# A change to a kernel

A Trainium2 kernel in raw Bass. Each change is traced through the code before it is run; then its result is given, and at the end why.

## The inputs

From the reference program:

~~~python
D_MODEL = 1024
BATCH = 1
SEQ = 256
DEPTH = 2
HEAD_DIM = 64
N_HEADS_A = 4
N_HEADS_B = 4
N_HEADS_C = 4
N_HEADS_D = 4
N_KV_D = 2
DIFF_DIM = HEAD_DIM // 2
IDX_HEADS = 8
IDX_DIM = 64
TOPK_MAX = 256
WINDOW = 128
BLOCK = 128
D_FF = 4 * D_MODEL
D_PLE = 256
ROPE_THETA = 10000.0
EPS = 1e-6
NEG_INF = -1e30
MIX_WIDTH = (N_HEADS_A + N_HEADS_B + N_HEADS_C + N_HEADS_D) * HEAD_DIM
SPLIT_WIDTHS = (
    N_HEADS_A * HEAD_DIM, N_HEADS_A * HEAD_DIM, N_HEADS_A * HEAD_DIM,
    IDX_HEADS * IDX_DIM, IDX_DIM, IDX_HEADS,
    N_HEADS_B * HEAD_DIM, N_HEADS_B * HEAD_DIM, N_HEADS_B * HEAD_DIM,
    N_HEADS_B,
    N_HEADS_C * HEAD_DIM, N_HEADS_C * HEAD_DIM, N_HEADS_C * HEAD_DIM,
    N_HEADS_D * HEAD_DIM, N_KV_D * HEAD_DIM, N_KV_D * HEAD_DIM,
)
D_IN = sum(SPLIT_WIDTHS)
D_MIX = D_MODEL
A_DIM = D_MIX // 4
A_GROUPS = 4
A_CHUNK = 128
B_HEAD_DIM = 128
B_DIM = D_MIX // 2
B_HEADS = B_DIM // B_HEAD_DIM
B_CONV = 4
B_CHUNK = 64
C_HEAD_DIM = 64
C_QBLOCK = 128
def setup_inputs(seed=0):
    out = dict(first_inputs(seed))
    for name, value in second_inputs(seed + 1).items():
        if name != "x":
            out[name + "_2"] = value
    return out
def setup_inputs(seed=0):
    import zlib
    import numpy as np
    out = dict(_drawn_inputs(seed))
    spreads = {}
    factors = {'lambda_q2': 3.304,
     'a_ln_g_2': 25.028,
     'a_ln_b_2': 28.665,
     'a_bs_2': 7.547,
     'b_norm_g_2': 14.982}
    for name, (base, spread) in spreads.items():
        noise = np.random.default_rng([zlib.crc32(name.encode()), seed]).standard_normal(out[name].shape)
        drawn = base * np.exp(spread * noise) if base else spread * noise
        out[name] = __import__('jax').numpy.asarray(drawn.astype(out[name].dtype))
    for name, factor in factors.items():
        out[name] = (out[name] * factor).astype(out[name].dtype)
    return out
~~~

## The kernel

This version passes the check below. Parts that the changes do not touch are left out, as marked.

~~~python
import math
from contextlib import ExitStack
import numpy as np
import concourse.bass as bass
from concourse import mybir
F32 = mybir.dt.float32
F32R = mybir.dt.float32r
I32 = mybir.dt.int32
U32 = mybir.dt.uint32
ALU = mybir.AluOpType
ACT = mybir.ActivationFunctionType
AX_X = mybir.AxisListType.X
P = 128
D = 1024
S = 256
NTB = S // P
KT = D // P
DEPTH = 2
# ... lines 19 to 40 left out
N_TAPS = DEPTH * 4 * 12
ALPHA = (2.0 * DEPTH) ** 0.25
R = 5
# ... lines 44 to 54 left out
def consts():
# ... lines 56 to 62 left out
    half = HD // 2
# ... lines 64 to 67 left out
    put("one", np.ones((P, 1)))
# ... lines 69 to 74 left out
    for tb in range(NTB):
# ... lines 76 to 104 left out
        self.sem, self.made, self.seen = sem, 0, {}
# ... lines 106 to 108 left out
def build(nc, at, n_const, const_d, w, out_d):
# ... lines 110 to 130 left out
    xTh, xTl = xT[:, 0], xT[:, 1]
    X = sb("X", [P, NTB, D])
    XN = sb("XN", [P, NTB, D])
# ... lines 134 to 136 left out
    ARENA = sb("ARENA", [P, ARENA_N])
# ... lines 138 to 150 left out
    G = ctx.enter_context(nc.psum_tensor("G", [P, 6, 512], F32))
    T = [G[:, 4 + i, :] for i in range(2)]
    Sp = ctx.enter_context(nc.psum_tensor("Sp", [P, 2, 512], F32))
    def c(name):
        o, n = at[name]
        return C[:, o:o + n]
    ident = c("ident")
    small_at = [0]
    def small(n):
        o = small_at[0]
        small_at[0] += n
        assert small_at[0] <= 900
        return SM[:, o:o + n]
    p_bf, p_sink = small(8), small(8)
    p_lam = small(256).rearrange("p (v l d) -> p v l d", v=4, l=2)
    p_sub = small(128).rearrange("p (l d) -> p l d", l=2)
    p_alog, p_dt = small(8), small(8)
    p_bn = small(256).rearrange("p (l d) -> p l d", l=2)
    ssq, ms, rstd = small(2), small(2), small(2)
    posf = small(2)
    nmx = small(8).rearrange("p (b m) -> p b m", b=2)
# ... lines 172 to 177 stand in the diff
    gc16, kds8, eg8, bek8 = small(16), small(8), small(8), small(8)
    EGL = small(16).rearrange("p (t h c) -> p t h c", t=2, h=4)
    iws, cums = small(16).rearrange("p (t h) -> p t h", t=2), small(8).rearrange("p (t h) -> p t h", t=2)
    ea4 = small(4)
    ms8, r8 = small(8), small(8)
    bst = small(24).rearrange("p (t n) -> p t n", t=2)
    mv = small(4).rearrange("p (t n) -> p t n", t=2)
    def ar(o, n):
# ... lines 186 to 189 left out
    QKT = ar(o, 21 * S).rearrange("p (b s) -> p b s", b=21)
# ... lines 191 to 307 left out
    w_used = sig("w_used")
# ... lines 309 to 312 left out
    g_dve, g_act = sig("g_taken_dve"), sig("g_taken_act")
# ... lines 314 to 326 left out
    scores, taken = sig("scores_ready"), sig("scores_taken")
# ... lines 328 to 331 left out
    p_full, p_taken = sig("probs_transposed"), sig("probs_taken")
    c_rotated = sig("differential_heads_rotated")
# ... lines 334 to 355 left out
    n_use = {"pe": 0, "dve": 0, "act": 0}
# ... lines 357 to 391 left out
    for l in range(DEPTH):
# ... lines 393 to 400 left out
    for l in range(DEPTH):
# ... lines 402 to 409 left out
    def floats_of(use):
        return sum(m * D if c0 is None else 4 * m for _, c0, m in use)
# ... lines 412 to 416 left out
    def _(sp):
        def small_parameters():
            def load(dst, src):
                sp.dma_start(dst, src, allow_slow_non_contiguous=True).then_inc(loaded.sem, 16)
# ... lines 421 to 436 left out
        for tb in range(NTB):
            sp.dma_start(X[:, tb, :], w["x"][0, tb * P:(tb + 1) * P, :]).then_inc(x_loaded[tb].sem, 16)
        for n, use in enumerate(TILES):
# ... lines 440 to 442 left out
            if n >= R:
                sp.wait_ge(w_used.sem, n - R + 1)
            width = sum(x[2] for x in use)
            for src, c0, m in use:
                dst = slot_rows_of(ring, n % R, m) if c0 is None else slot_cols_of(ring, n % R, width)[:, :, c0:c0 + m]
                sp.dma_start(dst, src).then_inc(w_in_slot[n % R].sem, 16)
# ... lines 449 to 451 left out
        def expert(i, e):
            ds = bass.ds(e, 1)
            for j in range(UNITS_E):
                u, c0 = j % KT, HALF * (j // (2 * KT) % 2)
                sp.wait_ge(w_used.sem, i * UNITS_E + (U0 + j - KT + 1))
# ... lines 457 to 462 left out
        sp.wait_ge(w_used.sem, U0)
# ... lines 464 to 470 left out
        for q, (tb, cs) in enumerate([(0, slice(0, D)), (1, slice(0, D // 2)), (1, slice(D // 2, D))]):
# ... lines 472 to 485 left out
    UNITS = [(kind, j, tb) for tb in range(NTB) for kind, j in (("c", 0), ("c", 1), ("d", 0), ("b", 0), ("a", 0))]
    NU = len(UNITS)
# ... lines 488 to 498 left out
    def g_map(u, nk):
        h = G[:, 2 * (u % 2):2 * (u % 2) + 2, :].rearrange("p b (m s) -> p (b m) s", m=2)
        return h[:, :, 0:nk]
    QK_A = [(0, 2), (2, 2)]
    QK_I = [(4, 2), (6, 2), (8, 1)]
    QK_B = [(9, 2), (11, 2)]
    QK_C, QK_D = 13, 17
    N_CHOOSE = TOPK // 8
# ... lines 507 to 519 stand in the diff
    G_ACT = 2 * IN_N + 2 + NTB
    N_LOADED = 16 * 13
    N_ROWS = 16 * 2
    @block.tensor
    def _(pe):
        n_t, n_x, n_p = [0, 0], [0, 0], [0, 0]
        t_free = [None, None]
        made = {"dve": 0, "act": 0}
        need = [(0, 0)] * 4
        def weights():
            n = n_use["pe"]
            n_use["pe"] += 1
            pe.wait_ge(w_lo.sem, n + 1)
            return n % H, n % R
        def weights_high():
            n = n_use["pe"]
            n_use["pe"] += 1
# ... lines 537 to 549 left out
        def banks_free(banks):
# ... lines 551 to 553 left out
            if a:
                pe.wait_ge(g_act.sem, a)
# ... lines 556 to 560 left out
        def bank_free_t(i):
            if t_free[i]:
                pe.wait_ge(t_free[i][0].sem, t_free[i][1])
        def transposes(i, pairs, parts=False, act_takes=False, other=False):
            if not other:
                bank_free_t(i)
            for dst, src in pairs:
                k = src.shape[0]
                last = pe.transpose(dst, src, ident[0:k, 0:k])
            n = n_x if parts else n_p if act_takes else n_t
            n[i] += 1
            t_free[i] = (x_taken[i] if parts else p_taken if act_takes else t_taken[i], n[i])
            last.then_inc((x_full[i] if parts else p_full if act_takes else t_full[i]).sem, 1)
        def all_evacuated():
            for i in range(2):
                bank_free_t(i)
        def token_transposes(src, tb, ready):
            for i in range(2):
                ready(tb)
                transposes(i, [(T[i][:, k * P:(k + 1) * P], src[:, tb, (4 * i + k) * P:(4 * i + k + 1) * P]) for k in range(4)], parts=True)
        def cols_tile(slots, j, tb, width, bank, groups=range(4), product=product):
            bh, bl = slot_cols_of(ring_hi, slots[0], width), slot_cols_of(ring_lo, slots[1], width)
            toks = slice(tb * P, (tb + 1) * P)
            for k in groups:
                last = product(G[:, bank, 0:width], xTh[:, 4 * j + k, toks], xTl[:, 4 * j + k, toks], bh[:, k, :], bl[:, k, :],
                               j == 0 and k == 0, j == 1 and k == 3)
            return last
        def rows_tile(slots, m, ah, al, k0, n, tb, out, groups=range(4), product=product):
# ... lines 589 to 598 left out
        def lead(src, ready, part, banks_of, slots_per_half, tail, after_first=None, ahead=1):
            slots = []
            def high(j):
                if j == 0:
                    bank_free_t(0)
                if j == slots_per_half:
                    bank_free_t(1)
# ... lines 606 to 626 left out
            for j in range(LEAD):
                if j == 0:
                    bank_free_t(0)
                if j == slots_per_half:
                    bank_free_t(1)
# ... lines 632 to 640 left out
                last.then_inc(w_used.sem, 1)
# ... lines 642 to 646 left out
        def chunk_cols(width, banks, by):
            banks_free(banks)
            for j in range(2):
# ... lines 650 to 652 left out
                last.then_inc(w_used.sem, 1)
# ... lines 654 to 657 left out
        def product_rows(ah, al, n_tiles, by, behind, tail, rows_made=None):
            banks_free(range(4))
            for t in range(n_tiles - LEAD):
# ... lines 661 to 665 left out
                last.then_inc(w_used.sem, 1)
# ... lines 667 to 670 left out
            for tb in range(NTB):
                for j in range(LEAD):
# ... lines 673 to 681 left out
                    if tb:
                        last.then_inc(w_used.sem, 1)
# ... lines 684 to 686 left out
        def product_tokens(src, ready, by, tail, after_first=None):
            lead(src, ready, lambda slots, j, tb, groups, product: rows_tile(slots, 2, xTh, xTl, 2 * j, KT, tb, g_of(tb), groups, product),
                 lambda j, tb: [2 * tb, 2 * tb + 1], 2, tail, after_first)
            tokens_made(by)
        def turns(n, bank):
            for _ in range(n):
                pe.transpose(bank[:, 0:P], ident, ident)
        pe.wait_ge(c_loaded[0].sem, 16)
        for l in range(DEPTH):
# ... lines 696 to 702 left out
                turns(10, G[:, 3, :])
            first_cols(XN, xn_block, [512, 512], ("act",), NTB, ahead=2)
            sp2 = Sp[:, :, :].rearrange("p b n -> p (b n)")
            def head_source(q, tb):
                col = QK_COLS[q]
                if isinstance(col, tuple):
                    return IKD[:, {A_IK: 0, D_K: 1, D_K + 64: 2}[col[1]], tb, :]
                return PROJ[:, tb, col:col + P]
# ... lines 711 to 719 stand in the diff
                    pe.wait_ge(idx_taken.sem, len(DOTS) * l + r)
                for h in range(h0, h0 + n):
                    p0 = 64 * (h % 2)
                    last = pe.matmul(dot_map(sp2, tb, h), QKT[p0:p0 + 64, 4 + h // 2, tb * P:(tb + 1) * P], QKT[p0:p0 + 64, 8, 0:P * (tb + 1)],
                                     start=True, stop=True)
                last.then_inc(idx_s.sem, 1)
            for i in range(2, 5):
                b = 2 * (i % 2)
                banks_free([b, b + 1])
                for j in range(2):
# ... lines 730 to 732 left out
                    last.then_inc(w_used.sem, 1)
                    if (i, j) == (2, 1) and l == 0:
                        pe.wait_ge(rows_loaded.sem, N_ROWS)
                        transposes(0, [(T[0][:, 0:N_TAPS], TAPS), (T[0][:, N_TAPS:N_TAPS + 8], ABS)])
# ... lines 737 to 744 left out
                    if (i, j) == (3, 1):
                        bank_free_t(0)
# ... lines 747 to 759 left out
            def last_columns(j, tb):
                bank = Sp[:, j // 2, :] if tb else G[:, 2 - 2 * (j // 2), :]
# ... lines 762 to 764 left out
                for k in range(4):
                    kk = 4 * (j % 2) + k
                    last = product(bank[:, 0:width], xTh[:, kk, toks], xTl[:, kk, toks], bh[:, k, :], bl[:, k, :], kk == 0, kk == KT - 1)
                if tb:
                    last.then_inc(w_used.sem, 1)
# ... lines 770 to 778 left out
            def logits(u):
# ... lines 780 to 796 left out
                for n, m in enumerate(ORDER):
                    p0, qb, kb, kd = mp[m][:4]
                    if kind == "c" and n == 2:
                        last.then_inc(pe_own.sem, 1)
                        pe_own.made += 1
                        pe.wait_ge(pe_own.sem, pe_own.made)
                    last = pe.matmul(out[:, m, :], QKT[p0:p0 + kd, qb, tb * P:(tb + 1) * P], QKT[p0:p0 + kd, kb, 0:nk],
                                     start=False, stop=True, skip_group_check=True)
                last.then_inc(scores.sem, 1)
            def prob_transposes(u, kb):
                if kb == 0:
                    pe.wait_ge(probs.sem, probs.next("pe"))
# ... lines 809 to 817 stand in the diff
                for m in range(4):
                    vcol, o_ = mp[m][4:]
                    for kb in range(tb + 1):
                        for toks in HALVES:
                            last = pe.matmul(T[1][toks, o_ * 64:(o_ + 1) * 64], PT[:, kb, m, toks], PROJ[:, kb, vcol:vcol + 64],
                                             start=(kb == 0), stop=(kb == tb), skip_group_check=True)
                last.then_inc(pv_done.sem, 1)
            def output_transposes(tb, half):
                if half:
                    pe.wait_ge(cd_ready.sem, NTB * l + tb + 1)
# ... lines 828 to 834 stand in the diff
                if other:
                    half_taken.append(t_free[0])
                    t_free[0] = kept
            half_taken = []
            out_slots = []
            def out_rows(j, tb, groups=range(4)):
                if len(out_slots) == j:
                    out_slots.append(weights())
                bh, bl = slot_rows_of(ring_hi, out_slots[j][0], 2), slot_rows_of(ring_lo, out_slots[j][1], 2)
                toks = slice(tb * P, (tb + 1) * P)
                dst = G[:, 2:4, :] if tb else Sp
                for q in groups:
                    k, h = q // 2, q % 2
                    kk = (2 * j + k + 4) % KT
                    cs = slice(h * 512, (h + 1) * 512)
                    last = product(dst[:, h, :], xTh[:, kk, toks], xTl[:, kk, toks], bh[:, k, cs], bl[:, k, cs], j == 0 and k == 0, j == 3 and k == 1)
                return last
            rotated_transposes(QK_C, 0, c_rotated)
            pe.wait_ge(idx_taken.sem, len(DOTS) * (l + 1))
            last_columns(0, 1)
            banks_free(range(4))
            bank_free_t(0)
            logits(0)
            logits(1)
            rotated_transposes(QK_D, 0, d_rotated)
            last_columns(1, 1)
            bank_free_t(1)
# ... lines 862 to 897 stand in the diff
            output_transposes(1, 0)
            out_rows(1, 1).then_inc(w_used.sem, 1)
            bank_free_t(0)
            out_rows(2, 1).then_inc(w_used.sem, 1)
            out_rows(3, 1, range(1))
            token_transposes(XN, 0, xn_block)
            out_rows(3, 1, range(1, 4)).then_inc(w_used.sem, 1)
            chunk_made([0, 1], ("dve",))
            chunk_made([2, 3], ("dve",))
            def hidden(ch):
                pe.wait_ge(hb_ready.sem, hb_ready.next("pe"))
                for j in range(2):
                    transposes(j, [(T[j][:, k * 256 + tb * P:k * 256 + tb * P + P],
                                    HB[:, ch % 2, tb, (2 * j + k) * P:(2 * j + k + 1) * P]) for k in range(2) for tb in range(NTB)], parts=True)
            def hidden_bank(ch, m):
                return G[:, m, :] if ch % 2 == 0 else T[m] if m < 2 else Sp[:, m - 2, :]
            def hidden_columns(ch, j):
                slots = weights()
                bh, bl = slot_cols_of(ring_hi, slots[0], 512), slot_cols_of(ring_lo, slots[1], 512)
                for m in range(4):
                    ms_ = slice(m * P, (m + 1) * P)
                    out = hidden_bank(ch, m)
                    if j == 0 and m % 2 == 0:
                        if ch == 2:
                            banks_free([m, m + 1])
                        elif ch == 3:
                            bank_free_t(0)
                            bank_free_t(1)
                        else:
                            pe.wait_ge(h_added.sem, 2 * (N_HT * l + ch - 4) + m // 2 + 1)
                    for k in range(4):
                        kk = 4 * j + k
                        pe.matmul(out.rearrange("p (w s) -> p w s", w=2), bh[:, k, ms_], xT[:, :, kk, :], start=kk == 0, stop=False, skip_group_check=True)
                        last = pe.matmul(out[:, 0:S], bl[:, k, ms_], xTh[:, kk, :], start=False, stop=kk == KT - 1, skip_group_check=True)
                    if j == 1 and m == 1:
                        last.then_inc(h_full.sem, 1)
                last.then_inc(w_used.sem, 1)
# ... lines 935 to 942 left out
            t_free[0] = t_free[1] = (h_added, 2 * N_HT * (l + 1) - 1)
# ... lines 944 to 946 left out
            def own_embedding():
                pe.wait_ge(misc_loaded.sem, 16 * (l + 1))
                transposes(0, [(T[0][:, k * 256 + tb * P:k * 256 + tb * P + P], PLE[:, tb, k * P:(k + 1) * P])
# ... lines 950 to 953 left out
            def embed_second():
                pe.wait_ge(a2pe.sem, a2pe.next("pe"))
                last = rows_tile(embed, 2, PLETh, PLETl, 0, 2, 1, Sp)
                last.then_inc(w_used.sem, 1)
            product_tokens(X, x_block, ("act",), lambda: token_transposes(XN, 0, xn_block) if l + 1 < DEPTH else token_transposes(X, 0, x_block), embed_second)
        def dilated_logits(u):
# ... lines 960 to 963 left out
            for m in ORDER:
                p0, qb, kb, kd = mp[m][:4]
                out = (T[m // 2] if u == 0 else G[:, m // 2, :])[:, (m % 2) * nk:(m % 2 + 1) * nk]
                last = pe.matmul(out, QKT2[p0:p0 + kd, qb, u * P:(u + 1) * P], QKT2[p0:p0 + kd, kb, 0:nk], start=True, stop=True)
            last.then_inc(scores.sem, 1)
            if u == 0:
                t_free[0] = t_free[1] = (taken, taken.seen.get("pe0", 0) + 1)
            taken.next("pe0")
        def dilated_transposes(u, kb):
            if kb == 0:
                pe.wait_ge(probs.sem, probs.next("pe"))
            transposes(1, [(T[1][:, m * P:(m + 1) * P], L2[:, u, m, kb * P:(kb + 1) * P]) for m in range(4)])
        def dilated_values(u):
            bank_free_t(1)
# ... lines 978 to 984 left out
        for l in range(DEPTH):
            def chunk_dots(bank, q0):
                for i in range(8):
                    tb, h = i // 4, i % 4
                    for rows in HALVES:
                        toks = slice(tb * P + rows.start, tb * P + rows.stop)
                        last = pe.matmul(bank[rows, i * CHUNK:(i + 1) * CHUNK], CV[:, 4 + h, toks], CV[:, q0 + h, toks], start=True, stop=True,
# ... lines 992 to 995 left out
            for q, i in enumerate(SEQ2):
                n0, n1 = IN2_CHUNKS[i]
                b = 2 * (q % 2)
                if 1 <= i <= 3:
                    banks_free([b, b + 1])
                    out = G[:, b:b + 2, :].rearrange("p b (m s) -> p (b m) s", m=2)
                    for j in range(2):
                        sh, sl = weights()
                        wh, wl = slot_cols_of(ring_hi, sh, 512), slot_cols_of(ring_lo, sl, 512)
                        for m in range(4):
                            ms_ = slice(m * P, (m + 1) * P)
                            for k in range(4):
                                first = j == 0 and k == 0
                                last = product(out[:, m, :], wh[:, k, ms_], wl[:, k, ms_], xTh[:, 4 * j + k, :], xTl[:, 4 * j + k, :],
                                               first and m % 2 == 0, j == 1 and k == 3, skip_group_check=True)
                        last.then_inc(w_used.sem, 1)
# ... lines 1012 to 1014 left out
                if i == 5:
                    pe.wait_ge(misc_loaded.sem, 16 * (DEPTH + l + 1))
                    transposes(0, [(T[0][:, g * P:(g + 1) * P], WSA[:, g, :]) for g in range(4)])
                if i == 2:
                    pe.wait_ge(d2pe.sem, d2pe.next("pe"))
                    bank_free_t(0)
                    for tb in range(NTB):
                        pe.matmul(T[0][:, tb * 4:tb * 4 + 4], c("chunk_upper"), GL[:, tb, :], start=True, stop=True)
                    for tb in range(NTB):
                        last = pe.matmul(T[0][:, 8 + tb * 4:12 + tb * 4], c("chunk_ones"), GL[:, tb, :], start=True, stop=True)
                    n_t[0] += 1
                    t_free[0] = (t_taken[0], n_t[0])
# ... lines 1027 to 1032 left out
                    bank_free_t(1)
                    for tb in range(NTB):
                        for h in range(H2):
                            for rows in HALVES:
                                last = pe.matmul(T[1][rows, (4 * tb + h) * CHUNK:(4 * tb + h + 1) * CHUNK], BETA[:, tb, h:h + 1].to_broadcast([P, CHUNK]),
                                                 ident[:, rows], start=True, stop=True, skip_group_check=True)
                    last.then_inc(pe2d.sem, 1)
                    t_free[1] = (beta_taken, l + 1)
                if i == 1:
                    bank_free_t(1)
# ... lines 1043 to 1054 left out
                if i == 6:
                    pe.wait_ge(d2pe.sem, d2pe.next("pe"))
                    bank_free_t(0)
                    chunk_dots(T[0], 4).then_inc(pe2d.sem, 1)
                    t_free[0] = (kk_taken, l + 1)
# ... lines 1060 to 1070 left out
            bank_free_t(1)
            chunk_dots(T[1], 0).then_inc(pe2d.sem, 1)
            t_free[1] = (kq_taken, l + 1)
            for lv in range(1, LEVELS):
# ... lines 1075 to 1095 left out
                if lv <= NTB:
                    tb = lv - 1
                    transposes(0, [(T[0][:, h * P:(h + 1) * P], CV[:, 4 + h, tb * P:(tb + 1) * P]) for h in range(H2)])
# ... lines 1099 to 1109 left out
            pe.wait_ge(taken.sem, taken.seen["pe0"])
# ... lines 1111 to 1243 left out
        def expert_pe(i, first=False):
            def columns_e(j):
# ... lines 1246 to 1250 left out
                last.then_inc(w_used.sem, 1)
# ... lines 1252 to 1257 left out
            def down_e(hf, c0, c1):
                hi8, lo8 = (a[:, :, :].rearrange("p u n -> p (u n)") for a in (e_hi, e_lo))
                for c_ in range(c0, c1):
# ... lines 1261 to 1266 left out
                    if (o_ + 512) // HALF > o_ // HALF:
                        last.then_inc(w_used.sem, 1)
            if first:
# ... lines 1270 to 1272 left out
            for j in range(4 * KT):
                if first and j == 4:
# ... lines 1275 to 1280 left out
                if j == 3 and not first:
                    pe.wait_ge(m_y.sem, i)
                    scatter(0)
                if j == KT - 1 and not first:
                    pe.wait_ge(m_acc.sem, 2 * i + 2)
                    scatter(1)
                if first and j == KT:
                    token_of_slot(1)
                if j == KT + 4:
                    if not first:
# ... lines 1291 to 1322 left out
    def _(act):
# ... lines 1324 to 1326 left out
        def high_parts(upto):
            while n_hi[0] < min(upto, U0):
# ... lines 1329 to 1333 left out
                if n >= H:
                    act.wait_ge(w_used.sem, n - H + 1)
                nc.scalar.activation(ring_hi[:, n % H, 0:m], ring[:, n % R, 0:m], ACT.Copy).then_inc(w_hi.sem, 1)
        def met(n, ahead=H - 1):
            n_use["act"] += n
            high_parts(n_use["act"] + ahead)
        def full(n, ahead=H - 1):
            met(n, ahead)
            act.wait_ge(w_used.sem, n_use["act"])
# ... lines 1343 to 1345 left out
        def evac(dst):
            t1()
            n = dst.free_size()
            nc.scalar.activation(dst, T[1][:, 0:n].rearrange("p (k s) -> p k s", k=dst.shape[1]), ACT.Copy).then_inc(t_taken[1].sem, 1)
        def high_evac(i, dst, bank=None):
            n_x[i] += 1
            act.wait_ge(x_full[i].sem, n_x[i])
            nc.scalar.activation(dst, (T[i] if bank is None else bank)[:, :].rearrange("p (k s) -> p k s", k=dst.shape[1]), ACT.Copy).then_inc(x_hi[i].sem, 1)
        def high_evac_half(dst):
            high_evac(0, dst)
        def block_evac(tb):
            for i in range(2):
                high_evac(i, xTh[:, 4 * i:4 * i + 4, tb * P:(tb + 1) * P])
# ... lines 1359 to 1363 left out
        def block_sum(tb):
            if tb == 0:
                act.wait_ge(g_half.sem, g_half.next("act"))
            else:
                act.wait_ge(w_used.sem, n_use["act"])
        def mean_square_of_product(tb, src=G):
# ... lines 1370 to 1385 left out
        def heads_evac(dst, bank=T[0]):
            act.wait_ge(p_full.sem, p_full.next("act"))
            n = dst.free_size()
            nc.scalar.activation(dst, bank[:, 0:n].rearrange("p (k s) -> p k s", k=dst.shape[1]), ACT.Copy).then_inc(p_taken.sem, 1)
        def exps(u):
            kind, j, tb = UNITS[u]
            nk = P * (tb + 1)
            act.wait_ge(maxed.sem, maxed.next("act"))
            if kind == "d":
                nc.scalar.activation(esk[:, u % 2, :], esk[:, u % 2, :], ACT.Exp)
            for m in range(4):
                last = nc.scalar.activation(PROBS[:, u % 2, m, 0:nk], g_map(u, nk)[:, m, :], ACT.Exp, scale=SCALE[kind],
                                            bias=nmx[:, u % 2, m:m + 1], accum_out=rsum[:, u % 2, m:m + 1])
            last.then_inc(probs.sem, 1)
        for l in range(DEPTH):
            if l == 0:
# ... lines 1402 to 1404 left out
                high_evac(0, xTh[:, 0:4, 0:P])
                high_parts(1)
                high_evac(1, xTh[:, 4:8, 0:P])
# ... lines 1408 to 1412 left out
            def columns_taken(i, tb, src):
                c0 = 0
                for n0, n1 in IN_CHUNKS[i]:
                    last = nc.scalar.activation(PROJ[:, tb, n0:n1], src[:, c0:c0 + n1 - n0], ACT.Copy)
                    c0 += n1 - n0
                last.then_inc(g_act.sem, 1)
# ... lines 1419 to 1434 left out
            for i in range(5):
                full(1)
                if i == 3:
                    heads_evac(QKT[:, 8:9, :])
                    evac(QKT[:, 9:11, :])
                if i == 4:
                    heads_evac(QKT[:, 0:2, :])
                    evac(QKT[:, 2:4, :])
                    dots_taken(1)
                full(1)
                for tb in range(NTB):
                    columns_taken(i, tb, G[:, 2 * (i % 2) + tb, :])
                if i == 2 and l == 0:
                    act.wait_ge(d2a.sem, d2a.next("act"))
                    nc.scalar.activation(RWh, RW[:, :, :], ACT.Copy)
                    nc.scalar.activation(lamt, lamt, ACT.Exp).then_inc(a2d.sem, 1)
                if i == 2:
                    heads_evac(QKT[:, 4:6, :])
                    evac(QKT[:, 6:8, :])
# ... lines 1454 to 1456 left out
            heads_evac(QKT[:, 11:13, :])
            met(0, LEAD)
            dots_taken(2)
            act.wait_ge(d2a.sem, d2a.next("act"))
            step(act, nc.scalar.activation(GL[:, :, :], GL[:, :, :], ACT.Abs), astep)
            step(act, nc.scalar.activation(GL[:, :, :], GL[:, :, :], ACT.Exp, scale=-1.0), astep)
            nc.scalar.activation(GL[:, :, :], GL[:, :, :], ACT.Ln, bias=c("one")).then_inc(a2d.sem, 1)
            act.wait_ge(in_half.sem, 2 * l + 1)
            columns_taken(5, 0, G[:, 2, :])
# ... lines 1466 to 1480 stand in the diff
                    high_evac_half(xTh[:, 0:4, 0:P])
# ... lines 1482 to 1492 stand in the diff
                    columns_taken(6, 1, Sp[:, 1, :])
            def mixed(tb):
                mean_square_of_product(tb, G if tb else Sp)
                if tb == 0:
                    high_evac_half(xTh[:, 0:4, P:2 * P])
                    met(0, 1)
            normed_in(4, mixed)
            n_up = n_use["act"]
            def hidden_side(ch):
                for m in range(2):
                    if m == 0:
                        act.wait_ge(h_full.sem, N_HT * l + ch - 1)
                    else:
                        act.wait_ge(w_used.sem, n_up + 2 * (ch + 1))
# ... lines 1507 to 1512 left out
            for ch in range(9):
                if ch < 2:
                    full(2)
                    b = 2 * (ch % 2)
                    nc.scalar.activation(HB[:, ch % 2, :, :], G[:, b:b + 2, :], ACT.Relu).then_inc(g_act.sem, 1)
# ... lines 1518 to 1521 left out
                if ch in (1, 2):
                    for j in range(2):
                        high_evac(j, hTh[:, 4 * ch - 4 + 2 * j:4 * ch - 2 + 2 * j, :])
# ... lines 1525 to 1529 left out
            high_evac(0, PLETh[:, :, :])
# ... lines 1531 to 1539 left out
            act.wait_ge(w_used.sem, n_use["act"])
# ... lines 1541 to 1543 left out
            def gate(tb):
                block_sum(tb)
                nc.scalar.activation(XN[:, tb, :], G[:, 2 * tb:2 * tb + 2, :].rearrange("p b n -> p (b n)"), ACT.Sigmoid).then_inc(g_act.sem, 1)
                if tb == 0 and l + 1 < DEPTH:
                    met(0, 1)
            if l + 1 < DEPTH:
# ... lines 1550 to 1557 left out
        for l in range(DEPTH):
            met(0, LEAD)
            block_evac(1)
            def norms(o_):
# ... lines 1562 to 1564 left out
                nc.scalar.activation(sq, sq, ACT.Exp, scale=-0.5).then_inc(a2d.sem, 1)
# ... lines 1566 to 1571 left out
            def dilated_exps(u):
                act.wait_ge(maxed.sem, maxed.next("act"))
                nk = P * (u + 1)
                for m in range(4):
                    last = nc.scalar.activation(L2[:, u, m, 0:nk], L2[:, u, m, 0:nk], ACT.Exp,
# ... lines 1577 to 1586 left out
            for q, i in enumerate(SEQ2):
                n0, n1 = IN2_CHUNKS[i]
                b = 2 * (q % 2)
                if i == 4:
# ... lines 1591 to 1594 left out
                    act.wait_ge(w_used.sem, n_use["act"])
                else:
                    full(2)
                if i in (0, 4):
# ... lines 1599 to 1601 left out
                    last.then_inc(g_act.sem, 1)
                elif i <= 3:
                    nc.scalar.activation(PAD[:, 4 * (i - 1) + 2:4 * i, 3:], G[:, b + 1, :].rearrange("p (m s) -> p m s", m=2), ACT.Copy).then_inc(g_act.sem, 1)
                else:
                    o_ = BA2 + (n0 - 2560)
                    nc.scalar.activation(P2[:, 1, o_:o_ + n1 - n0], G[:, b + 1, 0:n1 - n0], ACT.Copy).then_inc(g_act.sem, 1)
                if i == 5:
                    act.wait_ge(d2a.sem, d2a.next("act"))
                    step(act, nc.scalar.activation(GL[:, :, :], GL[:, :, :], ACT.Abs), astep)
                    nc.scalar.activation(BETA[:, :, :], P2[:, :, BA2:BA2 + 4], ACT.Exp, scale=-1.0)
                    step(act, nc.scalar.activation(GL[:, :, :], GL[:, :, :], ACT.Exp, scale=-1.0), astep)
                    nc.scalar.activation(ea4, p_alog[:, 4 * l:4 * l + 4], ACT.Exp)
                    nc.scalar.activation(GL[:, :, :], GL[:, :, :], ACT.Ln, bias=c("one")).then_inc(a2d.sem, 1)
                if i == 2:
                    act.wait_ge(d2a.sem, d2a.next("act"))
                    nc.scalar.activation(kds8, ms8, ACT.Exp)
                    nc.scalar.activation(eg8, gc16[:, 0:8], ACT.Exp)
                    for half in range(2):
                        nc.scalar.activation(EGL[:, :, :, half], Sp[:, :, :].rearrange("p t (h s) -> p t h s", h=4)[:, :, :, half * CHUNK + CHUNK - 1], ACT.Exp)
                    nc.scalar.activation(EGB[:, :, :], Sp[:, :, :], ACT.Exp)
                    nc.scalar.activation(DC, DC, ACT.Exp).then_inc(a2d.sem, 1)
# ... lines 1623 to 1629 left out
            for lv in range(1, LEVELS):
                for tb in range(NTB):
                    accumulated(tb, lv)
                if lv <= NTB:
                    tb = lv - 1
                    t1()
                    for h in range(H2):
                        last = nc.scalar.activation(VB[:, tb * 4 + h, :], T[1][:, h * P:(h + 1) * P], ACT.Copy, scale=BETA[:, tb, h:h + 1])
# ... lines 1638 to 1660 left out
            if l == 0:
                met(0, LEAD)
                block_evac(1)
                for ch in range(NCH2 + 1):
                    if ch < NCH2:
                        full(2)
                        if ch >= 2:
                            act.wait_ge(hb_ready.sem, 2 * DEPTH + ch - 1)
                        b = 2 * (ch % 2)
                        nc.scalar.activation(HS[:, ch % 2, :, :], G[:, b:b + 2, 0:CH2], ACT.Silu).then_inc(silu_ready.sem, 1)
                    if ch:
                        high_evac((ch - 1) % 2, hT2h[:, 2 * ch - 2:2 * ch, :])
# ... lines 1673 to 1685 left out
        def result(n):
            act.wait_ge(w_used.sem, n * UNITS_E + U0)
            nc.scalar.activation(YBh[:, :], Sp[:, :, :].rearrange("p b n -> p (b n)"), ACT.Copy).then_inc(m_yh.sem, 1)
        def expert_act(i, first=False):
            def high_part(j):
                u = j % KT
                act.wait_ge(e_slot[u].sem, i * (16 * UNITS_E // KT) + 16 * (j // KT + 1))
                act.wait_ge(w_used.sem, i * UNITS_E + (U0 + j - KT + 1))
                nc.scalar.activation(e_hi[:, u, :], e_raw[:, u, :], ACT.Copy).then_inc(w_hi.sem, 1)
            def gates(hf):
                act.wait_ge(w_used.sem, i * UNITS_E + (U0 + (2 * hf + 1) * KT))
# ... lines 1697 to 1701 left out
            for j in range(UNITS_E):
# ... lines 1703 to 1708 left out
                if first and j == KT - 1:
                    act.wait_ge(d2a.sem, d2a.next("act"))
                    nc.scalar.activation(PR[:, :, 0:1], PR[:, :, 0:1], ACT.Exp).then_inc(a2d.sem, 1)
# ... lines 1712 to 1721 left out
        act.wait_ge(w_used.sem, U0)
# ... lines 1723 to 1731 left out
        act.wait_ge(w_used.sem, n_all * UNITS_E + U0)
# ... lines 1733 to 1741 left out
    def _(dve):
# ... lines 1743 to 1766 left out
        def full(n, ahead=H - 1):
            met(n, ahead)
            dve.wait_ge(w_used.sem, n_use["dve"])
        def low_evac(i, dst, high, bank=None):
            n_x[i] += 1
            dve.wait_ge(x_hi[i].sem, n_x[i])
            v.tensor_tensor(dst, (T[i] if bank is None else bank)[:, :].rearrange("p (k s) -> p k s", k=dst.shape[1]), high.bitcast(F32), ALU.subtract).then_inc(x_taken[i].sem, 1)
        def block_sum(tb):
            if tb == 0:
                dve.wait_ge(g_half.sem, g_half.next("dve"))
            else:
                dve.wait_ge(w_used.sem, n_use["dve"])
# ... lines 1779 to 1804 left out
        def g_tokens(tb, src=G):
            return src[:, 2 * tb:2 * tb + 2, :].rearrange("p b n -> p (b n)")
        def normed_product(tb, gain, src=G):
# ... lines 1808 to 1872 left out
        for l in range(DEPTH):
# ... lines 1874 to 1909 left out
            for i in range(5):
# ... lines 1911 to 1919 left out
                dve.wait_ge(g_act.sem, l * G_ACT + 2 * (i + 1))
# ... lines 1921 to 1961 left out
            def out(u):
# ... lines 1963 to 1967 left out
                dst = XN[:, tb, o0:o0 + 64 * n].rearrange("p (m d) -> p m d", m=n)
# ... lines 1969 to 2034 left out
            for ch in range(9):
                if ch < 2:
                    met(2)
                    dve.wait_ge(g_act.sem, l * G_ACT + 2 * IN_N + ch + 1)
# ... lines 2039 to 2064 left out
            def gated_embedding(tb):
                if tb == 0:
                    dve.wait_ge(a2d.sem, a2d.next("dve"))
                dve.wait_ge(g_act.sem, l * G_ACT + 2 * IN_N + 2 + 1 + tb)
# ... lines 2069 to 2090 left out
        def post_norm(f_of, ready, dst, s, gains_no, s_out=d2p, s_back=p2d, between=None):
# ... lines 2092 to 2112 left out
        for l in range(DEPTH):
# ... lines 2114 to 2167 left out
            for q, i in enumerate(SEQ2):
# ... lines 2169 to 2189 left out
                dve.wait_ge(w_used.sem, n_use["dve"])
# ... lines 2191 to 2195 left out
                dve.wait_ge(g_act.sem, DEPTH * G_ACT + l * len(IN2_CHUNKS) + q + 1)
# ... lines 2197 to 2239 left out
            for lv in range(1, LEVELS):
# ... lines 2241 to 2261 left out
                if 3 <= lv <= NTB + 2:
                    tb = lv - 3
                    if tb == 0:
                        dve.wait_ge(g_act.sem, DEPTH * G_ACT + (l + 1) * len(IN2_CHUNKS))
# ... lines 2266 to 2392 left out
        def expert_dve(i, first=False):
# ... lines 2394 to 2397 left out
            def gated_e(hf):
                dve.wait_ge(m_silu.sem, i * 2 + (hf + 1))
                dve.wait_ge(w_used.sem, i * UNITS_E + (U0 + (2 * hf + 2) * KT))
# ... lines 2401 to 2453 left out
        for tb in range(NTB):
# ... lines 2455 to 2468 left out
        dve.wait_ge(vec_loaded[0].sem, 16 * 4 * DEPTH)
# ... lines 2470 to 2478 left out
    def _(pool):
        g = nc.gpsimd
        def load(dst, src, s=loaded):
            pool.dma_start(dst, src, allow_slow_non_contiguous=True).then_inc(s.sem, 16)
        def power(dst, src, n, s):
            g.tensor_tensor(dst, src, c("mhalf")[:, 0:n], ALU.pow).then_inc(s.sem, 1)
# ... lines 2485 to 2502 left out
        def asked(dst, src, n, s_in=d2p, s_out=p2d):
# ... lines 2504 to 2523 left out
        for l in range(DEPTH):
# ... lines 2525 to 2542 left out
            pool.wait_ge(g_act.sem, l * G_ACT + 10)
            differential(0)
            pool.wait_ge(g_act.sem, l * G_ACT + 11)
            sliding(0)
            differential(1)
            pool.wait_ge(g_act.sem, l * G_ACT + 13)
# ... lines 2549 to 2628 left out
~~~

## The check

Each version is built for the chip and then run in the instruction-level simulator with its race detector on. The run must end, and the outputs must be finite and agree with the reference within bounds. A version can fail by a data race, a semaphore race, a deadlock, NaN or inf, wrong values, a read of memory that it has not written, or a refusal by the build. The simulator fills memory that was never written with NaN and refuses most reads of bytes that still belong to an earlier tile.

## Change 1, to the kernel above

~~~diff
--- before.py
+++ after.py
@@ -172,6 +172,7 @@
     rsum = small(8).rearrange("p (b m) -> p b m", b=2)
     esk = small(8).rearrange("p (b m) -> p b m", b=2)
     rinv = small(8).rearrange("p (b m) -> p b m", b=2)
+    warm = small(DEPTH)
     nsink = small(4)
     lamt = small(4)
     top8 = small(8)
@@ -507,13 +508,13 @@
     def prob_bank(u, kb):
         return G[:, 0, :] if kb == 1 and u >= NU - 2 else T[0]
     def half_bank(tb, half):
-        return G[:, 1, :] if tb == 1 and half == 1 else T[0]
+        return T[0] if half == 0 else G[:, 1, :] if tb else Sp[:, 0, :]
     HIGH_AT = (2, 3, 5, 6)
     LOW_AT = (2, 4)
     LOW_MID = (5,)
     LOW_HALVES = (6, 7)
     COLS_AT = (2, 3)
-    CHOOSE_AT = (0, 1, 1, 2, 2, 2)
+    CHOOSE_AT = (1, 1, 1, 1, 2, 2)
     assert sum(CHOOSE_AT) == N_CHOOSE
     IN_N = len(IN_CHUNKS)
     N_HT = 6
@@ -711,9 +712,10 @@
             def head_transposes(i, first, n):
                 transposes(i, [(T[i][:, k * S + tb * P:k * S + tb * P + P], head_source(first + k, tb)) for k in range(n) for tb in range(NTB)],
                            act_takes=i == 0)
-            def rotated_transposes(first, tb, s):
+            def rotated_transposes(first, tb, s, bank=None):
                 pe.wait_ge(s.sem, NTB * l + tb + 1)
-                transposes(0, [(T[0][:, k * P:(k + 1) * P], head_source(first + k, tb)) for k in range(4)], act_takes=True)
+                dst = T[0] if bank is None else bank
+                transposes(0, [(dst[:, k * P:(k + 1) * P], head_source(first + k, tb)) for k in range(4)], act_takes=True, other=bank is not None)
             def index_dots(r):
                 tb, h0, n = DOTS[r]
                 if r:
@@ -809,9 +811,12 @@
                 bank = prob_bank(u, kb)
                 transposes(0, [(bank[:, m * P:(m + 1) * P], PROBS[:, u % 2, m, kb * P:(kb + 1) * P]) for m in range(4)], act_takes=True,
                            other=kb == 1 and u >= NU - 2)
-            def values(u):
+            def values(u, taken=None):
                 kind, j, tb = UNITS[u]
-                bank_free_t(0)
+                if taken is None:
+                    bank_free_t(0)
+                else:
+                    pe.wait_ge(taken[0].sem, taken[1])
                 if u:
                     pe.wait_ge(o_ready.sem, NU * l + u)
                 mp = maps(kind, j)
@@ -828,7 +833,7 @@
                 else:
                     pe.wait_ge(o_ready.sem, NU * l + NU // 2 * (tb + 1))
                 bank = half_bank(tb, half)
-                other = tb == 1 and half == 1
+                other = half == 1
                 kept = t_free[0]
                 transposes(0, [(bank[:, k * P:(k + 1) * P], XN[:, tb, (4 * half + k) * P:(4 * half + k + 1) * P]) for k in range(4)], parts=True,
                            other=other)
@@ -862,36 +867,40 @@
             for u in range(NU):
                 tb = UNITS[u][2]
                 prob_transposes(u, 0)
+                if u == 3:
+                    pe.wait_ge(c_taken[0].sem, c_taken[1])
                 if u + 2 < NU:
                     logits(u + 2)
                 if tb:
                     prob_transposes(u, 1)
+                probs_taken = t_free[0]
                 if u == 5:
+                    out_rows(1, 0, range(2))
                     output_transposes(0, 0)
-                    out_rows(1, 0)
+                    out_rows(1, 0, range(2, 4))
                 if u in (6, 7):
-                    if u == 6:
-                        bank_free_t(0)
                     out_rows(2, 0, range(2 * (u - 6), 2 * (u - 5)))
                 if u == 8:
                     out_rows(3, 0, range(2))
                     output_transposes(1, 1)
                 if u == 9:
                     out_rows(3, 0, range(2, 4)).then_inc(g_half.sem, 1)
-                    pe.wait_ge(half_taken[0][0].sem, half_taken[0][1])
+                    pe.wait_ge(half_taken[1][0].sem, half_taken[1][1])
                     out_rows(0, 1, range(2))
-                values(u)
+                values(u, probs_taken)
                 if u == 2:
                     last_columns(2, 1)
-                    rotated_transposes(QK_C, 1, c_rotated)
-                    bank_free_t(0)
+                    pe.wait_ge(g_act.sem, G_ACT * l + 2 * IN_N - 1)
+                    kept = t_free[0]
+                    rotated_transposes(QK_C, 1, c_rotated, Sp[:, 0, :])
+                    c_taken, t_free[0] = t_free[0], kept
                 if u == 3:
                     rotated_transposes(QK_D, 1, d_rotated)
                     output_transposes(0, 1)
                     last_columns(3, 1)
                 if u == 4:
                     pe.wait_ge(g_act.sem, G_ACT * l + 2 * IN_N)
-                    bank_free_t(0)
+                    pe.wait_ge(half_taken[0][0].sem, half_taken[0][1])
                     out_rows(0, 0)
             made["act"] += NTB
             out_rows(0, 1, range(2, 4)).then_inc(w_used.sem, 1)
@@ -1466,15 +1475,19 @@
             act.wait_ge(in_half.sem, 2 * l + 2)
             columns_taken(6, 0, G[:, 0, :])
             heads_evac(QKT[:, QK_C:QK_C + 4, 0:P])
+            nc.scalar.activation(warm[:, l:l + 1], c("one"), ACT.Exp)
             heads_evac(QKT[:, QK_D:QK_D + 4, 0:P])
             exps(0)
             exps(1)
-            act.wait_ge(w_used.sem, n_use["act"] + 2)
-            columns_taken(5, 1, Sp[:, 0, :])
             n_used = n_use["act"]
             for u in range(NU):
                 for kb in range(UNITS[u][2] + 1):
                     heads_evac(PT[:, kb, :, :], prob_bank(u, kb))
+                if u == 0:
+                    act.wait_ge(w_used.sem, n_used + 2)
+                    columns_taken(5, 1, Sp[:, 0, :])
+                if u == 2:
+                    exps(3)
                 if u in HIGH_AT:
                     met(1, LEAD)
                 if u == 5:
@@ -1482,11 +1495,11 @@
                 if u == 8:
                     high_evac(0, xTh[:, 4:8, P:2 * P], half_bank(1, 1))
                 if u == 2:
-                    heads_evac(QKT[:, QK_C:QK_C + 4, P:2 * P])
+                    heads_evac(QKT[:, QK_C:QK_C + 4, P:2 * P], Sp[:, 0, :])
                 if u == 3:
                     heads_evac(QKT[:, QK_D:QK_D + 4, P:2 * P])
-                    high_evac_half(xTh[:, 4:8, 0:P])
-                if u + 2 < NU:
+                    high_evac(0, xTh[:, 4:8, 0:P], half_bank(0, 1))
+                if u + 2 < NU and u != 1:
                     exps(u + 2)
                 if u == 3:
                     act.wait_ge(w_used.sem, n_used + 4)
~~~

### Trace

1. Hunks in order.
 - `warm = small(DEPTH)`: two more floats in SM.
 - `half_bank`: (0,1) moves from T[0] to Sp bank 0. `CHOOSE_AT` is re-spread.
 - `rotated_transposes` gains `bank`, passing `other`.
 - `values` gains `taken`, replacing `bank_free_t(0)`.
 - `output_transposes`: `other = half == 1`, so `half_taken` collects two entries per layer.
 - PE unit loop: `c_taken` wait at u=3, `out_rows(1, 0)` split, the u=6 wait removed, `half_taken[1]` at u=9, C heads of block 1 into Sp bank 0 behind a `g_act` wait, `half_taken[0]` at u=4.
 - ACT: a `warm` Exp, `columns_taken(5, 1)` moved into u=0, `exps(3)` moved into u=2, two evacuations read Sp bank 0.

2. Space and legality of `warm`. Adding the `small` calls: 672 through `p_bn`, 680 through `posf`, 712 through `rinv`, 714 with `warm`, and 858 after `mv`. The assert allows 900. `c("one")` is [P,1], and ACT has already used it as a bias in the same layer, so it is loaded. Each layer writes its own column and nothing reads it. SBUF in and out is legal for ScalarE. This place is clean.

3. `CHOOSE_AT`: 0+1+1+2+2+2 = 8 and 1+1+1+1+2+2 = 8, so the assert holds. The running totals become 1,2,3,4,6,8 against 0,1,2,4,6,8: never later than before. The only novelty is one round at index 0. The DVE lines that use it are left out, so whether its index scores are complete by then stays undecided.

4. `g_act` count for the new PE wait. Chunks 0 to 4 give 10, (5,0) gives 11, (6,0) 12, (5,1) 13, (6,1) 14. `IN_N` is therefore 7, and `G_ACT * l + 2 * IN_N - 1` is 13, exactly the end of ACT's read of Sp bank 0 in `columns_taken(5, 1, Sp[:, 0, :])`. That read waits on `w_used` at `n_used + 2`. `n_used` equals the `n_use["act"]` used before, and PE's `last_columns(1, 1)` supplies the second increment before its unit loop. ACT reaches it after the evacuation of unit 0's transposes, which PE issues without needing 13. No cycle arises. Pool's wait for 13 precedes later work, after `differential(1)`, so the C heads of block 1 do not hang on it.

5. Is the order of `p_full` on PE the order of ACT's `heads_evac`? PE: C0, D0, prob 0, 1, 2, C1, prob 3, D1, prob 4. ACT: C0, D0, PT 0, PT 1, PT 2, `exps(3)`, C1, `exps(4)`, PT 3, D1, `exps(5)`. The two orders agree, and C1 is written to and read from Sp bank 0 on both sides. 512 columns fill one bank.

6. Can delaying `exps(3)` deadlock? It needs `logits(3)`, issued at PE's u=1. Of the exps, `prob_transposes(2, 0)` needs only `exps(2)`, which ACT still runs at u=0. `prob_transposes(3, 0)` needs `exps(3)`, which ACT reaches straight after PT 2. PROBS slot 1 was last read by `prob_transposes(1, 0)`, whose completion ACT has already awaited in `heads_evac`. The guard `u != 1` keeps unit 3 from running twice, so exps run 0,1,2,3,4,5 to 9 in order.

7. Who waits for C1 now that `bank_free_t(0)` after it is gone? Its first consumer is unit 5, block 1's first "c" unit, through `logits(5)` at u=3. There PE first executes `pe.wait_ge(c_taken[0].sem, c_taken[1])`. `logits(4)` at u=2 belongs to block 0. `kept` returns T[0]'s owner to prob 2, so `prob_transposes(3, 0)` still waits for T[0]. D1 goes to T[0] after its own `bank_free_t(0)`, and `prob_transposes(4, 0)` waits for D1 before `logits(7)` reads it at u=5. This ordering holds.

8. Sp bank 0 over time: columns (5,1) read at 13; C1 written, evacuated, awaited by `c_taken` at u=3; `output_transposes(0, 1)` written later in u=3; then `out_rows(0, 0)` at u=4. `last_columns(2, 1)` and `(3, 1)` use `Sp[:, j // 2, :]`, bank 1. Before `out_rows(0, 0)` PE waits for `g_act` at 14 and for `half_taken[0]`, which is `x_taken[0]`, raised by DVE's low part after ACT's high part. On the PE and ACT sides every owner change of the bank has a wait.

9. DVE's low part of (0,1): does it read Sp bank 0? `low_evac` takes `bank`, but its calls lie in left-out lines that the diff does not change. If a call passes `half_bank(tb, half)`, it follows the move; if it uses the default T[0] it would subtract from a different transpose. The helper already takes block and half as arguments and already redirected (1,1), which favours a general call. Printed lines show no fault here.

10. `half_taken` indices: (0,1) is appended at u=3, (1,1) at u=8. u=4 uses [0], u=9 uses [1]; the list is recreated per layer. Order of `x_full[0]`: PE (0,1), (0,0), (1,1), (1,0); ACT reads u=3 `4:8,0:P`, then `0:4,0:P`, then `half_bank(1, 1)` at u=8, then the last half in `mixed`. They match.

11. Removed wait at u=6. `out_rows(2, 0)` uses kk = (4+k+4)%8 = 0,1, from (0,0), transposed into T[0] at u=5. After it, `t_free[0]` is `x_taken[0]`, and `prob_transposes(6, 0)` at the start of u=6 calls `bank_free_t(0)` on it. `out_rows(1, 0)` uses kk 6,7, from (0,1), awaited at u=4. Its split by q leaves the start flag only on j=0, and the slot is fetched once by `len(out_slots) == j`. So the removed wait was redundant.

12. `values(u, probs_taken)`: the value is captured after the last prob transpose of the unit, so it names that `p_taken` count even where `output_transposes(0, 0)` has since replaced `t_free[0]`. For u=8 and 9, with kb=1 in G bank 0, `transposes` still records `p_taken`. PT is fully evacuated before the value matmuls read it. For DVE, (0,0) must now be taken before prob 6 rather than before `values(5)`, a later point than formerly, so the old DVE order still suffices.

13. Weighing: no printed line gives a race, cycle or illegal operand. The riskiest access is the reuse of Sp bank 0 by C1, then (0,1), then `out_rows(0, 0)`, closed by the `c_taken` wait and `pe.wait_ge(half_taken[0][0].sem, half_taken[0][1])`. The residual doubt is the unseen DVE call of step 9, followed by the earlier choose round of step 3. The forecast is that the check will be passed.

Verdict before the run: it passes the check (chance of passing: 77 in 100).

### Result

The version passed the check.

## Why change 1 passed

A near version failed with a data race:

~~~text
RaceCondition: Single-core race (core 0)
WRITE(ARENA) without proper synchronization with prior op READ(ARENA) which is PE instruction #513, but this WRITE is only synchronized with PE instructions through #506.
Prior Instruction I-1716 :  PE Matmult out=[dt.float32@G_set+1024:[[3072, 128], [1, 256]]] in=[dt.float32@ARENA_set+10648:[[17472, 32], [1, 256]], dt.float32@ARENA_set+10264:[[17472, 32], [1, 128]]] start_tensor_calc=False stop_tensor_calc=True tile_size=(32, 128) tile_position=(0, 0) 
[cut]
~~~

From that version to this one:

~~~diff
--- before.py
+++ after.py
@@ -868,4 +868,6 @@
                 tb = UNITS[u][2]
                 prob_transposes(u, 0)
+                if u == 3:
+                    pe.wait_ge(c_taken[0].sem, c_taken[1])
                 if u + 2 < NU:
                     logits(u + 2)
@@ -895,5 +897,4 @@
                 if u == 3:
                     rotated_transposes(QK_D, 1, d_rotated)
-                    pe.wait_ge(c_taken[0].sem, c_taken[1])
                     output_transposes(0, 1)
                     last_columns(3, 1)
~~~

The likeliest break was the hand-over of block 1's rotated C heads. They now pass through `Sp[:, 0, :]`, and the old `bank_free_t(0)` behind `rotated_transposes` is gone. ACT copies them into `QKT[:, QK_C:QK_C + 4, P:2 * P]`, and `logits(5)`, the first "c" unit of block 1, issued at u=3, reads them. `pe.wait_ge(c_taken[0].sem, c_taken[1])` at the head of that trip, before `logits(u + 2)`, keeps the read behind the copy.

The near version placed the same wait after `rotated_transposes(QK_D, 1, d_rotated)`, still ahead of `output_transposes(0, 1)`. That protected the Sp bank but not QKT, because `logits(5)` had already been issued. The message fits: a 32-partition matmul with 256 columns into `G_set+1024` is bank 2, an odd unit with two blocks. Its operand offsets differ by 10648 - 10264 = 384, which is two QKT blocks of 256 less the 128-token query offset. The ARENA write ordered only through PE #506 is likely ACT's evacuation of those heads; the message does not name it. It arrived after the read at #513, with nothing to order the two.

The deciding rule comes from the code and the message: a consumer on another engine needs a wait that covers its producer's evacuation before its own issue.

On a chip. No chip run of this version is shown, and a pass in the simulator leaves that open.

The trace in hindsight. The forecast was right. Step 7 decided it: it named `logits(5)` at u=3 as the first reader of C1 and the `c_taken` wait ahead of it, which is exactly the line the near version had too late. Step 8 closed the later reuse of Sp bank 0.



Steps 3 and 9 rested on left-out DVE lines: the earlier choose round, and the bank that the low part of (0,1) reads. Step 9 leaned on a guess that the call passes `half_bank`. The pass settles both for the simulator.

To carry over. When a transpose's destination moves off a shared bank and the old bank wait goes with it, find the first reader of the evacuated copy as well as the next writer of the new bank, and check that the replacement wait precedes both in the issuing engine's order.
